# A change to a kernel

A Trainium2 kernel in Tile for eight cores. Each change is traced through the code before it is run; then its result is given, and at the end why.

## The inputs

From the reference program:

~~~python
D_MODEL = 1024
BATCH = 1
SEQ = 2048
DEPTH = 1
EPS = 1e-6
D_MIX = D_MODEL
POOL_WINDOWS = (2, 4, 8, 16)
POOL_GROUPS = 4
D_POOL = D_MIX // 4
POOL_GROUP_DIM = D_POOL // POOL_GROUPS
D_SSD = D_MIX // 2
SSD_HEAD_DIM = 64
SSD_HEADS = D_SSD // SSD_HEAD_DIM
SSD_GROUPS = 2
SSD_STATE = 128
SSD_CONV = 4
SSD_CHUNK = 128
D_SSD_XBC = D_SSD + 2 * SSD_GROUPS * SSD_STATE
D_MLSTM = D_MIX // 4
MLSTM_HEAD_DIM = 64
MLSTM_HEADS = D_MLSTM // MLSTM_HEAD_DIM
MLSTM_CONV = 4
MLSTM_CHUNK = 128
D_FF = 2816
FFN_CONV = 3
IN_SIZES = (D_POOL, D_SSD, D_SSD_XBC, SSD_HEADS, 2 * D_MLSTM, D_MLSTM, D_MLSTM, MLSTM_HEADS, MLSTM_HEADS)
IN_COLS = D_POOL + D_SSD + D_SSD_XBC + SSD_HEADS + 4 * D_MLSTM + 2 * MLSTM_HEADS
kernel_name = "hybrid_pool_ssd_mlstm_convffn"
_first_inputs = setup_float32
_narrow_inputs = setup_float32
~~~

The reference program's inputs, by name, type and shape, before any split over the cores:

~~~text
x: bfloat16 [1, 2048, 1024]
pre_mix_norm: bfloat16 [1, 1024]
w_in: bfloat16 [1, 1024, 2832]
pool_w: bfloat16 [1, 4, 64, 64]
pool_b: bfloat16 [1, 256]
pool_scale: bfloat16 [1, 256]
ssd_conv_w: bfloat16 [1, 4, 1024]
ssd_conv_b: bfloat16 [1, 1024]
ssd_dt_bias: bfloat16 [1, 8]
ssd_a_log: bfloat16 [1, 8]
ssd_d: bfloat16 [1, 8]
ssd_norm: bfloat16 [1, 512]
mlstm_conv_w: bfloat16 [1, 4, 512]
mlstm_conv_b: bfloat16 [1, 512]
mlstm_i_bias: bfloat16 [1, 4]
mlstm_f_bias: bfloat16 [1, 4]
mlstm_norm: bfloat16 [1, 256]
w_out: bfloat16 [1, 1024, 1024]
post_mix_norm: bfloat16 [1, 1024]
pre_ffn_norm: bfloat16 [1, 1024]
ffn_w_up: bfloat16 [1, 1024, 5632]
ffn_conv_w: bfloat16 [1, 3, 5632]
ffn_conv_b: bfloat16 [1, 5632]
ffn_w_down: bfloat16 [1, 2816, 1024]
post_ffn_norm: bfloat16 [1, 1024]
~~~

## The kernel

This version passes the check below. Parts that the changes do not touch are left out, as marked.

~~~python
import numpy as np
import ml_dtypes
import concourse.bass as bass
from concourse import mybir
from concourse.kernels.custom_comms.mesh import tile_mesh_allgather_device
from concourse.replica_groups import get_cc_xor_peer_info
F32 = mybir.dt.float32
BF = mybir.dt.bfloat16
AF = mybir.ActivationFunctionType
OP = mybir.AluOpType
AX = mybir.AxisListType
PSUM = bass.MemoryType.PSUM
GROUPS = [list(range(8))]
EPS = 1e-6
NEG = -1e30
NFF = 22
def input_shard_spec():
    return {}
NP = 5
LAG = 5
def exchange(tc, dst, src, after=None):
    with tc.collective(replica_groups=GROUPS, shared_outs=[dst], sems=1) as cc:
        (sem,) = cc.sems
        inc = cc.remote_dma_broadcast_einops(dst, src, remote_sem=sem, repeat="R p f -> S p R f")
        if after is not None:
            with tc.issue_after(cc.last_trigger.ins):
                after()
        cc.wait_inc(sem, inc, acquire=[dst])
# ... lines 29 to 62 left out
def kernel(tc, ins, outs):
# ... lines 64 to 71 left out
    with (
        tc.tile_pool(name="keep", bufs=1) as keep,
        tc.tile_pool(name="wup", bufs=3) as wup,
        tc.tile_pool(name="jkp", bufs=3) as jkp,
        tc.tile_pool(name="psA", bufs=4, space=PSUM) as psA,
        tc.tile_pool(name="psB", bufs=2, space=PSUM) as psB,
        tc.tile_pool(name="psI", bufs=2, space=PSUM) as psI,
    ):
        def pa():
            return psA.tile([128, 512], F32, name="pa")
        def pb():
            return psB.tile([128, 512], F32, name="pb")
        def pi():
            return psI.tile([128, 512], F32, name="pi")
        warm = keep.tile([128, 512], BF, name="warm")
        nc.vector.memset(warm[:], 0.0)
        epst = keep.tile([128, 1], F32, name="epst")
        nc.vector.memset(epst[:], EPS)
        mhalf = keep.tile([128, 1], F32, name="mhalf")
        nc.vector.memset(mhalf[:], -0.5)
        def rsq(out_ap, in_ap, n):
            np_ = in_ap.shape[0]
            nc.scalar.activation(out=out_ap, in_=in_ap, func=AF.Ln, scale=1.0 / n, bias=epst[0:np_, :])
            nc.scalar.activation(out=out_ap, in_=out_ap, func=AF.Exp, scale=-0.5)
# ... lines 96 to 98 left out
        x_sb = keep.tile([128, 2, 1024], BF, name="x_sb")
        xh = keep.tile([16, 1024], BF, name="xh")
        per = keep.tile([128, 64], F32, name="per")
        cf = keep.tile([128, 384], F32, name="cf")
        cb = keep.tile([128, 256], BF, name="cb")
        csel = keep.tile([128, 1536], BF, name="csel")
        st = keep.tile([60, 128], BF, name="st")
        stb = keep.tile([18, 128], BF, name="stb")
        stf = keep.tile([88, 2, 128], BF, name="stf")
        smr = keep.tile([1, 32], BF, name="smr")
        pw = keep.tile([128, 2, 128], BF, name="pw")
        nc.vector.memset(pw[:], 0.0)
        npm = keep.tile([128, 1024], BF, name="npm")
        npf = keep.tile([128, 1024], BF, name="npf")
# ... lines 113 to 116 left out
        st0 = keep.tile([8, 128], BF, name="st0")
# ... lines 118 to 123 left out
        identb, maskneg = cb[:, 0:128], cb[:, 128:256]
        identf, trif, onesf = cf[:, 0:128], cf[:, 128:256], cf[:, 256:384]
        offs = {}
        def load_rows(tile, eng, names):
            r = 0
            for nm, n in names:
                a = ins[nm]
                src = a[0, :, :].rearrange("k (n f) -> (k n) f", f=128) if len(a.shape) == 3 else a[0, :].rearrange("(n f) -> n f", f=128)
                eng.dma_start(out=tile[r:r + n, :], in_=src)
                offs[nm] = r
                r += n
# ... lines 135 to 139 left out
        mhold = keep.tile([1, 128], BF, name="mhold")
        nc.vector.memset(mhold[:], 1.0)
        sm = keep.tile([128, 32], BF, name="sm")
        yT = keep.tile([128, 8, 256], BF, name="yT")
        prm = keep.tile([128, 60], F32, name="prm")
        prn = keep.tile([128, 18], F32, name="prn")
        prm0 = keep.tile([128, 8], F32, name="prm0")
        prf = keep.tile([128, 2, 88], F32, name="prf")
        wo = keep.tile([128, 8, 1024], BF, name="wo")
        mw = keep.tile([128, 2, 1024], BF, name="mw")
        sq2 = keep.tile([128, 2, 8], F32, name="sq2")
        sc = keep.tile([128, 2, 8], F32, name="sc")
        dgx = keep.tile([128, 2, 2, 128], BF, name="dgx")
        ss = keep.tile([128, 4], F32, name="ss")
        selh = keep.tile([16, 8, 16], BF, name="selh")
        def PN(nm, i):
            return prn[:, offs[nm] + i:offs[nm] + i + 1]
        def P(nm, i):
            return prm[:, offs[nm] + i:offs[nm] + i + 1]
        with tc.tile_pool(name="ph1", bufs=1) as ph, tc.tile_pool(name="wk1", bufs=2) as wk:
            w_in = ins["w_in"][0, :, :].rearrange("(k p) c -> p k c", p=128)
            w1b = ph.tile([128, 8, 264], BF, name="w1b")
            w2c = ph.tile([128, 8, 264], BF, name="w2c")
            w1a = [ph.tile([128, 8, 256], BF, name="w1a%d" % i) for i in range(3)]
            w2 = ph.tile([128, 8, 768], BF, name="w2")
            w3 = ph.tile([128, 8, 768], BF, name="w3")
# ... lines 166 to 184 left out
            def load_up(j, eng):
                t = wup.tile([128, 8, 2, 256], BF, name="wu")
                wu.append(t)
                return [eng.dma_start(out=t[:, :, s, :], in_=wur[:, :, s * 2816 + j * 256:s * 2816 + (j + 1) * 256]) for s in range(2)]
            def gated(dma, gate):
                tc.add_manual_dep(dma.ins, gate.ins.name,
                                  mybir.DependencyInfo(mybir.DependencyClass.Sync, mybir.DependencyReason.DATA),
                                  reason="bulk loads behind an exchange")
            def load_first(gate):
                for kk in (0, 4):
                    gated(nc.sync.dma_start(out=wo[:, kk:kk + 4, :], in_=wor[:, kk:kk + 4, :]), gate)
                gated(nc.sync.dma_start(out=npm[:], in_=ins["post_mix_norm"][0:1, :].to_broadcast([128, 1024])), gate)
                for j in range(3):
                    for d_ in load_up(j, nc.sync):
                        gated(d_, gate)
                nc.sync.dma_start(out=npf[:], in_=ins["post_ffn_norm"][0:1, :].to_broadcast([128, 1024]))
            start_order = tc.manual_schedule(engines={mybir.EngineType.DVE, mybir.EngineType.PE})
            start_order.__enter__()
            jall = ph.tile([128, 3, 1024], BF, name="jall", tag="recv")
            junk, junk2, junk3 = jall[:, 0, :], jall[:, 1, :], jall[0:16, 2, :]
            nc.vector.memset(ss[:], 1.0)
            R = ph.tile([128, 3, 12], F32, name="R")
            nc.vector.memset(R[:, 2, :], 0.0)
            E2 = ph.tile([128, 2, 12, 12], F32, name="E2")
            nc.vector.memset(E2[:], 0.0)
            coef = ph.tile([128, 12], F32, name="coef")
# ... lines 211 to 214 left out
            rs = ph.tile([128, 4], F32, name="rs")
# ... lines 216 to 218 left out
            dg = ph.tile([128, 3, 128], BF, name="dg")
            pz = pi()
            def keep_warm(n, src=None, p=None):
                for _ in range(n):
                    nc.tensor.matmul((pz if p is None else p)[:], lhsT=warm[:, 0:128], rhs=warm[:] if src is None else src, start=True, stop=True)
            keep_warm(13)
            tp = psB.tile([128, 512], BF, name="pb")
# ... lines 226 to 229 left out
            hT = ph.tile([128, 8, 272], BF, name="hT")
            def transposed(t):
                for kk in (0, 4):
                    p_ = pa()
                    for k in range(4):
                        nc.tensor.matmul(p_[:, k * 128:(k + 1) * 128], lhsT=x_sb[:, t, (kk + k) * 128:(kk + k + 1) * 128],
                                         rhs=dg[:, t, :], start=True, stop=True)
                    nc.vector.tensor_tensor(
                        out=hT[:, kk:kk + 4, 16 + t * 128:16 + (t + 1) * 128],
                        in0=p_[:].rearrange("p (k t) -> p k t", k=4),
                        in1=prm0[:, kk:kk + 4].unsqueeze(2).to_broadcast([128, 4, 128]), op=OP.mult)
            transposed(0)
            nc.vector.tensor_scalar(out=dg[0:16, 2, 0:16], in0=identb[0:16, 0:16], scalar1=rs[0:16, 2:3],
                                    scalar2=per[0:16, 48:49], op0=OP.mult, op1=OP.mult)
            transposed(1)
            keep_warm(4)
            ph_ = pb()
            for k in range(8):
                nc.tensor.matmul(ph_[:, k * 16:(k + 1) * 16], lhsT=xh[:, k * 128:(k + 1) * 128],
                                 rhs=dg[0:16, 2, 0:16], start=True, stop=True)
            nc.vector.tensor_tensor(out=hT[:, :, 0:16], in0=ph_[:, 0:128].rearrange("p (k t) -> p k t", k=8),
                                    in1=prm0[:, 0:8].unsqueeze(2).to_broadcast([128, 8, 16]), op=OP.mult)
            pg = pb()
            for t in range(2):
# ... lines 254 to 259 left out
            pg0 = pb()
            nc.tensor.matmul(pg0[:, 0:32], lhsT=mhold[:], rhs=smr[:], start=True, stop=True)
            nc.vector.tensor_copy(sm[:], pg0[:, 0:32])
            nc.scalar.activation(out=coef[:, 0:8], in_=sm[:, 16:24], func=AF.Exp)
            pgv = pg[:, 0:32].rearrange("p (t c) -> p t c", t=2)
            G = ph.tile([128, 2, 12], F32, name="G")
            nc.vector.tensor_tensor(out=G[:, :, 0:8], in0=pgv[:, :, 0:8],
                                    in1=sm[:, 0:8].unsqueeze(1).to_broadcast([128, 2, 8]), op=OP.add)
            nc.vector.scalar_tensor_tensor(out=G[:, :, 8:12], in0=pgv[:, :, 12:16], scalar=-1.0,
                                           in1=sm[:, 8:12].unsqueeze(1).to_broadcast([128, 2, 4]),
                                           op0=OP.mult, op1=OP.subtract)
            li = ph.tile([128, 2, 4], F32, name="li")
            nc.vector.tensor_tensor(out=li[:], in0=pgv[:, :, 8:12],
                                    in1=sm[:, 12:16].unsqueeze(1).to_broadcast([128, 2, 4]), op=OP.add)
            tp = psB.tile([128, 512], BF, name="pb")
            nc.tensor.transpose(tp[:, 0:60], st[:], identb[0:60, 0:60])
            nc.vector.tensor_copy(prm[:], tp[:, 0:60])
            nc.vector.tensor_scalar_mul(coef[:, 0:8], coef[:, 0:8], -1.0)
            start_order.__exit__(None, None, None)
            nc.vector.tensor_tensor(out=selh[:], in0=identb[0:16, 0:16].unsqueeze(1).to_broadcast([16, 8, 16]),
                                    in1=per[0:16, 56:64].unsqueeze(2).to_broadcast([16, 8, 16]), op=OP.mult)
            def rows_of(src, n, nm):
                s3 = ph.tile([128, 2, 3 * n], BF, name=nm + "s")
                ra = ph.tile([128, 2, n], F32, name=nm + "a")
                rb = ph.tile([128, 2, n], F32, name=nm + "b")
# ... lines 285 to 289 left out
                tp = psB.tile([128, 512], BF, name="pb")
                for t in range(2):
                    nc.tensor.transpose(tp[0:3 * n, t * 128:(t + 1) * 128], s3[:, t, :], identb)
                rw = ph.tile([128, 512], BF, name=nm)
                nc.gpsimd.memset(rw[:], 0.0)
                nc.vector.tensor_copy(rw[0:3 * n, :].rearrange("p (t b c) -> p t b c", t=2, b=2),
                                      tp[0:3 * n, 0:256].rearrange("p (t c) -> p t c", t=2).unsqueeze(2).to_broadcast([3 * n, 2, 2, 128]))
                return rw
            def decays(p_, sel, rw, inter, intra, bias0, bias1, ibias):
                nc.tensor.matmul(p_[:], lhsT=sel, rhs=rw[:], start=True, stop=False)
                nc.tensor.matmul(p_[:].rearrange("p (b c) -> p b c", c=128)[:, 1:4:2, :], lhsT=identb,
                                 rhs=maskneg.unsqueeze(1).to_broadcast([128, 2, 128]), start=False, stop=True)
                kw_ = {} if ibias is None else {"bias": ibias}
                nc.scalar.activation(out=inter, in_=p_[:].rearrange("p (b c) -> p b c", c=128)[:, 0:4:2, :], func=AF.Exp, **kw_)
                nc.scalar.activation(out=intra[:, 0:256], in_=p_[:, 128:384], func=AF.Exp, bias=bias0)
                return nc.scalar.activation(out=intra[:, 256:384], in_=p_[:, 384:512], func=AF.Exp, bias=bias1)
            def proj_T(wt, c, ncols):
                p_ = pa()
                for k in range(8):
                    nc.tensor.matmul(p_[:, 0:ncols], lhsT=wt[:, k, c:c + 128], rhs=hT[:, k, 272 - ncols:272],
                                     start=(k == 0), stop=(k == 7))
                return p_
            def conv(p_, wn, bn, tile_i, ntile, acc):
                nc.scalar.activation(out=acc, in_=p_[:, 3:259], func=AF.Identity,
                                     scale=P(wn, 3 * ntile + tile_i), bias=P(bn, tile_i))
                for k in (2, 1, 0):
                    nc.vector.scalar_tensor_tensor(out=acc, in0=p_[:, k:k + 256], scalar=P(wn, k * ntile + tile_i),
                                                   in1=acc, op0=OP.mult, op1=OP.add)
            xbcT = ph.tile([128, 8, 256], BF, name="xbcT")
            qkT = ph.tile([128, 2, 256], BF, name="qkT")
            qz = ph.tile([128, 4, 256], BF, name="qz")
            nc.gpsimd.memset(qz[:], 0.0)
            Pm = ph.tile([128, 8, 384], BF, name="Pm")
            CE = ph.tile([128, 8, 2, 128], BF, name="CE")
            acc6 = ph.tile([128, 8, 256], F32, name="acc6")
            def cx(i):
                conv(proj_T(w1a[i // 2], (i % 2) * 128, 259), "ssd_conv_w", "ssd_conv_b", i, 8, acc6[:, i, :])
            def ck(i):
                conv(proj_T(w2, i * 128, 259), "mlstm_conv_w", "mlstm_conv_b", i, 4, acc6[:, 4 + i, :])
            def dec(h):
                decays(pi(), csel[:, h * 128:(h + 1) * 128], rowsA, CE[:, h, :, :], Pm[:, h, :],
                       nA[:, 0, h:h + 1], nA[:, 1, h:h + 1], None)
            with tc.high_priority():
                sp = ph.tile([128, 2, 12], F32, name="sp")
                nG = ph.tile([128, 2, 12], F32, name="nG")
# ... lines 335 to 339 left out
            with tc.high_priority():
                nc.vector.tensor_tensor(out=R[:, 0:2, :], in0=sp[:], in1=coef[:].unsqueeze(1).to_broadcast([128, 2, 12]), op=OP.mult)
                pc = pb()
                nc.tensor.matmul(pc[:, 0:36], lhsT=trif, rhs=R[:].rearrange("p a b -> p (a b)"), start=True, stop=False,
                                 skip_group_check=True)
                nc.tensor.matmul(pc[:, 12:36].rearrange("p (a b) -> p a b", a=2), lhsT=onesf, rhs=R[:, 0:1, :].to_broadcast([128, 2, 12]),
                                 start=False, stop=False, skip_group_check=True)
                nc.tensor.matmul(pc[:, 24:36], lhsT=onesf, rhs=R[:, 1, :], start=False, stop=True, skip_group_check=True)
                cs = ph.tile([128, 3, 12], F32, name="cs")
                nc.vector.tensor_copy(cs[:], pc[:, 0:36].rearrange("p (a b) -> p a b", a=3))
                dAt = ph.tile([128, 2, 8], F32, name="dAt")
                nc.vector.tensor_tensor(out=dAt[:], in0=cs[:, 2:3, 0:8].to_broadcast([128, 2, 8]), in1=cs[:, 0:2, 0:8], op=OP.subtract)
                eW = ph.tile([128, 2, 8], F32, name="eW")
                nc.scalar.activation(out=eW[:], in_=dAt[:], func=AF.Exp)
                nA = ph.tile([128, 2, 8], F32, name="nA")
                nc.vector.tensor_scalar_mul(nA[:], cs[:, 0:2, 0:8], -1.0)
                rowsA = rows_of(cs[:, 0:2, 0:8], 8, "rowsA")
                gt = ph.tile([128, 2, 4], F32, name="gt")
# ... lines 358 to 361 left out
                grow = ph.tile([4, 256], F32, name="grow")
                nc.vector.tensor_copy(grow[:], pt[0:4, 0:256])
                mrow = ph.tile([4, 256], F32, name="mrow")
                nc.vector.tensor_tensor_scan(out=mrow[:], data0=grow[:], data1=grow[:], initial=-3e38, op0=OP.max, op1=OP.max)
                dm = ph.tile([4, 4], F32, name="dm")
                nc.vector.tensor_scalar_mul(dm[:], identf[0:4, 0:4], mrow[0:4, 255:256])
                pt = pb()
                for t in range(2):
                    nc.tensor.transpose(pt[:, t * 4:(t + 1) * 4], mrow[:, t * 128:(t + 1) * 128], identf[0:4, 0:4])
                nc.tensor.matmul(pt[:, 8:12], lhsT=onesf[0:4, :], rhs=dm[:], start=True, stop=True)
                mt = ph.tile([128, 3, 4], F32, name="mt")
                nc.vector.tensor_copy(mt[:], pt[:, 0:12].rearrange("p (a b) -> p a b", a=3))
            sds = ph.tile([1, 16], F32, name="sds")
            rds = ph.tile([1, 8, 16], F32, name="rds")
            with tc.high_priority():
                nc.vector.tensor_copy(sds[:, 0:12], cs[0:1, 2, :])
                nc.vector.tensor_copy(sds[:, 12:16], mt[0:1, 2, :])
# ... lines 379 to 381 left out
            with tc.high_priority():
                wl = ph.tile([128, 2, 4], F32, name="wl")
                nc.vector.tensor_tensor(out=wl[:], in0=gt[:], in1=mt[:, 2:3, :].to_broadcast([128, 2, 4]), op=OP.subtract)
                eS = ph.tile([128, 2, 8], F32, name="eS")
# ... lines 386 to 397 left out
            acc4 = ph.tile([128, 4, 256], F32, name="acc4")
            def cc_(i):
                conv(proj_T(w1b, (i - 6) * 128, 259), "ssd_conv_w", "ssd_conv_b", i, 8, acc4[:, i - 6, :])
            def cq(i):
                conv(proj_T(w2, i * 128, 259), "mlstm_conv_w", "mlstm_conv_b", i, 4, acc4[:, 2 + i, :])
# ... lines 403 to 407 left out
            va = ph.tile([128, 2, 4, 65], BF, name="va")
            nc.vector.memset(va[:, :, :, 64:65], 1.0)
            to = ph.tile([128, 2, 256], BF, name="to")
            p_ = pa()
            for t in range(2):
                for k in range(8):
# ... lines 414 to 417 left out
            Bt = ph.tile([128, 2, 2, 128], BF, name="Bt")
            X = ph.tile([128, 2, 512], BF, name="X")
            Xd = ph.tile([128, 2, 512], BF, name="Xd")
            kw = ph.tile([128, 2, 256], BF, name="kw")
            tps = []
            with tc.high_priority():
                for t in range(2):
                    tp = psB.tile([128, 1024], BF, name="pb")
                    tps.append(tp)
                    for i in range(2):
                        nc.tensor.transpose(tp[:, 512 + i * 128:512 + (i + 1) * 128], xbcT[:, 4 + i, t * 128:(t + 1) * 128], identb)
                    for i in range(4):
                        nc.tensor.transpose(tp[:, i * 128:(i + 1) * 128], xbcT[:, i, t * 128:(t + 1) * 128], identb)
                    for i in range(2):
                        nc.tensor.transpose(tp[:, 768 + i * 128:768 + (i + 1) * 128], qkT[:, i, t * 128:(t + 1) * 128], identb)
                    nc.vector.tensor_tensor(out=Xd[:, t, :].rearrange("p (h e) -> p h e", h=8),
                                            in0=tp[:, 0:512].rearrange("p (h e) -> p h e", h=8),
                                            in1=eS[:, t, :].unsqueeze(2).to_broadcast([128, 8, 64]), op=OP.mult)
                    nc.scalar.activation(out=Bt[:, t, :, :], in_=tp[:, 512:768].rearrange("p (g n) -> p g n", g=2), func=AF.Copy)
                    nc.vector.tensor_tensor(out=kw[:, t, :].rearrange("p (h e) -> p h e", h=4),
                                            in0=tp[:, 768:1024].rearrange("p (h e) -> p h e", h=4),
                                            in1=wl[:, t, :].unsqueeze(2).to_broadcast([128, 4, 64]), op=OP.mult)
                sendf = ph.tile([128, 321], F32, name="sendf")
                send = sendf[:].bitcast(BF)
                recvf = ph.tile([128, 8, 321], F32, name="recvf", tag="recv")
# ... lines 443 to 460 left out
            pt = pi()
            nc.tensor.matmul(pt[:, 0:128], lhsT=onesf[0:1, :], rhs=rds[:].rearrange("p r f -> p (r f)"), start=True, stop=True)
            if True:
                tot = ph.tile([128, 8, 16], F32, name="tot")
                nc.vector.tensor_copy(tot[:], pt[:, 0:128].rearrange("p (r f) -> p r f", r=8))
                nc.vector.tensor_tensor(out=E2[:, 0, 0:8, :], in0=tot[:, :, 0:12], in1=per[:, 0:8].unsqueeze(2).to_broadcast([128, 8, 12]), op=OP.mult)
                for n, sh in enumerate((1, 2, 4)):
                    nc.vector.tensor_tensor(out=E2[:, 1 - n % 2, 0:8, :], in0=E2[:, n % 2, 0:8, :], in1=E2[:, n % 2, sh:8 + sh, :], op=OP.add)
                E = E2[:, 1]
                LW = ph.tile([128, 8, 12], F32, name="LW")
                nc.vector.tensor_tensor(out=LW[:], in0=E[:, 1:9, :], in1=per[:, 8:16].unsqueeze(2).to_broadcast([128, 8, 12]), op=OP.add)
                nc.vector.tensor_tensor(out=tot[:, :, 12:16], in0=tot[:, :, 12:16], in1=tot[:, :, 8:12], op=OP.add)
                nc.vector.tensor_tensor(out=LW[:, :, 8:12], in0=LW[:, :, 8:12], in1=tot[:, :, 12:16], op=OP.add)
                pm = ph.tile([128, 4], F32, name="pm")
                nc.vector.tensor_reduce(out=pm[:], in_=LW[:, :, 8:12].rearrange("p j h -> p h j"), axis=AX.X, op=OP.max)
                nc.vector.tensor_tensor(out=pm[:], in0=pm[:], in1=E[:, 0, 8:12], op=OP.max)
                M = ph.tile([128, 2, 4], F32, name="M")
                nc.vector.tensor_tensor(out=M[:], in0=mt[:, 0:2, :], in1=pm[:].unsqueeze(1).to_broadcast([128, 2, 4]), op=OP.max)
                rowsM = rows_of(M[:], 4, "rowsM")
                nc.vector.tensor_tensor(out=LW[:, :, 8:12], in0=LW[:, :, 8:12], in1=pm[:].unsqueeze(1).to_broadcast([128, 8, 4]), op=OP.subtract)
                emt = ph.tile([128, 2, 4], F32, name="emt")
                nc.vector.scalar_tensor_tensor(out=emt[:], in0=cs[:, 0:2, 8:12], scalar=-1.0, in1=M[:], op0=OP.mult, op1=OP.subtract)
            for t in range(2):
                nc.vector.tensor_tensor(out=X[:, t, :].rearrange("p (h e) -> p h e", h=8),
                                        in0=tps[t][:, 0:512].rearrange("p (h e) -> p h e", h=8),
                                        in1=sp[:, t, 0:8].unsqueeze(2).to_broadcast([128, 8, 64]), op=OP.mult)
            tp = psB.tile([128, 512], BF, name="pb")
            nc.tensor.transpose(tp[:, 176:194], stb[:], identb[0:18, 0:18])
            nc.vector.tensor_copy(prn[:], tp[:, 176:194])
            nc.scalar.activation(out=xbcT[:, 6:8, :], in_=acc4[:, 0:2, :], func=AF.Silu)
            SS = ph.tile([128, 2, 384], BF, name="SS")
            for g in range(2):
                p_ = pa()
                nc.tensor.matmul(p_[:, 0:256], lhsT=xbcT[:, 4 + g, 0:128], rhs=xbcT[:, 6 + g, 0:256], start=True, stop=True)
                nc.tensor.matmul(p_[:, 256:384], lhsT=xbcT[:, 4 + g, 128:256], rhs=xbcT[:, 6 + g, 128:256], start=True, stop=True)
                nc.scalar.activation(out=SS[:, g, :], in_=p_[:, 0:384], func=AF.Copy)
            nc.gpsimd.tensor_tensor(out=CE[:, 0:4, :, :].rearrange("p h t c -> p h (t c)"),
# ... lines 498 to 505 left out
            wSM = ph.tile([128, 8, 12], BF, name="wSM")
            nc.scalar.activation(out=wSM[:], in_=LW[:], func=AF.Exp)
            nc.scalar.activation(out=emt[:], in_=emt[:], func=AF.Exp)
            pool4 = ph.tile([128, 7, 272], F32, name="pool4")
# ... lines 510 to 519 left out
            dec(5)
            p_ = pa()
            for t in range(2):
                for k in range(8):
# ... lines 524 to 526 left out
            sz = ph.tile([128, 2, 512], BF, name="sz")
            def zgate(t):
                p_ = pa()
                for k in range(8):
                    nc.tensor.matmul(p_[:], lhsT=hT[:, k, 16 + t * 128:16 + (t + 1) * 128], rhs=w3[:, k, 256:768],
                                     start=(k == 0), stop=(k == 7))
                zt = wk.tile([128, 512], BF, name="zt")
                nc.scalar.activation(out=zt[:], in_=p_[:], func=AF.Tanh, scale=0.5)
                nc.vector.scalar_tensor_tensor(out=sz[:, t, :], in0=zt[:], scalar=1.0, in1=p_[:], op0=OP.add, op1=OP.mult)
# ... lines 536 to 545 left out
            Qm = ph.tile([128, 4, 384], BF, name="Qm")
            EM = ph.tile([128, 4, 2, 128], BF, name="EM")
            def mdec(h):
                last_ = decays(pi(), csel[:, (8 + h) * 128:(9 + h) * 128], rowsM, EM[:, h, :, :], Qm[:, h, :],
                       gt[:, 0, h:h + 1], gt[:, 1, h:h + 1], pm[:, h:h + 1])
                i = h // 2
                p2 = pa()
                nc.tensor.matmul(p2[:, 0:256], lhsT=qkT[:, i, 0:128], rhs=qz[:, h, 0:256], start=True, stop=True)
                nc.tensor.matmul(p2[:, 256:384], lhsT=qkT[:, i, 128:256], rhs=qz[:, h, 128:256], start=True, stop=True)
                nc.vector.scalar_tensor_tensor(out=Qm[:, h, :], in0=p2[:, 0:384], scalar=0.125, in1=Qm[:, h, :],
                                               op0=OP.mult, op1=OP.mult)
                return last_
# ... lines 558 to 561 left out
            with tc.high_priority(60):
                tmpM = ph.tile([128, 7, 130], BF, name="tmpM")
                wM2 = ph.tile([128, 8, 2], BF, name="wM2")
# ... lines 565 to 567 left out
                for q in range(2):
                    ps_ = slice(q * 64, q * 64 + 64)
                    nc.vector.tensor_tensor(
                        out=tmpM[ps_, :, :].rearrange("p j (e i) -> p j e i", i=2),
                        in0=recv[ps_, 0:7, 512:642].rearrange("p j (e i) -> p j e i", i=2),
                        in1=wM2[ps_, 0:7, :].unsqueeze(2).to_broadcast([64, 7, 65, 2]),
                        op=OP.mult)
                pM = pb()
                for j in range(7):
                    nc.tensor.matmul(pM[:, 0:130], lhsT=identb, rhs=tmpM[:, j, :], start=(j == 0), stop=(j == 6))
                prevM = ph.tile([128, 130], BF, name="prevM")
                tmpS = ph.tile([128, 7, 512], BF, name="tmpS", tag="acc6")
                pS = pb()
                for j in range(7):
                    nc.vector.tensor_tensor(out=tmpS[:, j, :].rearrange("p (e h) -> p e h", h=8),
                                            in0=recv[:, j, 0:512].rearrange("p (e h) -> p e h", h=8),
                                            in1=wSM[:, j, 0:8].unsqueeze(1).to_broadcast([128, 64, 8]), op=OP.mult)
                    nc.tensor.matmul(pS[:], lhsT=identb, rhs=tmpS[:, j, :], start=(j == 0), stop=(j == 6))
                prevS = ph.tile([128, 512], BF, name="prevS")
            nc.scalar.activation(out=prevM[:].rearrange("p (i e) -> p i e", i=2), in_=pM[:, 0:130].rearrange("p (e i) -> p i e", i=2), func=AF.Copy, scale=0.125)
# ... lines 588 to 594 left out
            bs = ph.tile([128, 2], F32, name="bs")
            nc.vector.tensor_tensor(out=bs[:], in0=prn[:, offs["pool_b"]:offs["pool_b"] + 2],
                                    in1=prn[:, offs["pool_scale"]:offs["pool_scale"] + 2], op=OP.mult)
            pl = ph.tile([128, 2, 256], BF, name="pl")
            for i in range(2):
                gated(nc.vector.scalar_tensor_tensor(out=pl[:, i, :], in0=s4[:, i, 16:272], scalar=per[:, 49 + i:50 + i],
                                               in1=u[:, i, 16:272], op0=OP.mult, op1=OP.subtract), gates[0])
                p_ = pa()
                nc.tensor.matmul(p_[:, 0:256], lhsT=pw[:, i, :], rhs=pl[:, i, :], start=True, stop=True)
                nc.scalar.activation(out=yT[:, i, :], in_=p_[:, 0:256], func=AF.Identity, scale=PN("pool_scale", i), bias=bs[:, i:i + 1])
            Im = [pi(), pi()]
            for t in (1, 0):
                ts = slice(t * 128, (t + 1) * 128)
                for h in range(4):
                    o_ = Im[t][:, h * 65:(h + 1) * 65]
                    nc.tensor.matmul(o_, lhsT=Qm[:, h, ts], rhs=va[:, 0, h, :], start=(h == 0), stop=False, skip_group_check=True)
                    if t == 1:
                        nc.tensor.matmul(o_, lhsT=Qm[:, h, 256:384], rhs=va[:, 1, h, :], start=False, stop=False, skip_group_check=True)
            for t in (1, 0):
                for h in range(4):
                    nc.tensor.matmul(Im[t][:, h * 65:(h + 1) * 65], lhsT=EM[:, h, t, :], rhs=prevM[:, (h // 2) * 65:(h // 2 + 1) * 65],
                                     start=False, stop=(h == 3), skip_group_check=True)
            gsq = ph.tile([128, 2, 2, 4, 64], F32, name="gsq", tag="acc4")
            g_, sq = gsq[:, 0], gsq[:, 1]
            den = ph.tile([128, 2, 4], F32, name="den")
# ... lines 620 to 625 left out
            dD = ph.tile([128, 4, 128], BF, name="dD")
            nc.gpsimd.tensor_tensor(out=dD[:].rearrange("p j (a e) -> p j a e", a=2),
                                    in0=identb.rearrange("p (a e) -> p a e", a=2).unsqueeze(1).to_broadcast([128, 4, 2, 64]),
                                    in1=sm[:, 24:32].rearrange("p (j a) -> p j a", a=2).unsqueeze(3).to_broadcast([128, 4, 2, 64]),
                                    op=OP.mult)
            ys = ph.tile([128, 2, 512], BF, name="ys")
            ssy = ph.tile([128, 2], F32, name="ssy")
            def ssd_out(t):
                p_ = pa()
                for i in range(4):
                    nc.tensor.matmul(p_[:, i * 128:(i + 1) * 128], lhsT=xbcT[:, i, t * 128:(t + 1) * 128], rhs=dD[:, i, :],
                                     start=(i == 0), stop=False, skip_group_check=True)
                for h in range(8):
                    o_ = p_[:, h * 64:(h + 1) * 64]
                    hs_ = slice(h * 64, (h + 1) * 64)
                    nc.tensor.matmul(o_, lhsT=Pm[:, h, t * 128:(t + 1) * 128], rhs=X[:, 0, hs_],
                                     start=False, stop=False, skip_group_check=True)
                    if t == 1:
                        nc.tensor.matmul(o_, lhsT=Pm[:, h, 256:384], rhs=X[:, 1, hs_],
                                         start=False, stop=False, skip_group_check=True)
                for h in range(8):
                    nc.tensor.matmul(p_[:, h * 64:(h + 1) * 64], lhsT=CE[:, h, t, :], rhs=prevS[:, h * 64:(h + 1) * 64],
                                     start=False, stop=(h == 7), skip_group_check=True)
                nc.vector.scalar_tensor_tensor(out=ys[:, t, :], in0=p_[:], scalar=0.5, in1=sz[:, t, :], op0=OP.mult, op1=OP.mult)
                jk = wk.tile([128, 512], BF, name="jk")
                nc.scalar.activation(out=jk[:], in_=ys[:, t, :], func=AF.Square, accum_out=ssy[:, t:t + 1])
                rsy = wk.tile([128, 1], F32, name="rsy")
                rsq(rsy[:], ssy[:, t:t + 1], 512)
                dgy = wk.tile([128, 128], BF, name="dgy")
                nc.vector.tensor_scalar_mul(dgy[:], identb, rsy[:])
                p_ = pa()
                for i in range(4):
                    nc.tensor.matmul(p_[:, i * 128:(i + 1) * 128], lhsT=ys[:, t, i * 128:(i + 1) * 128], rhs=dgy[:], start=True, stop=True)
                nc.vector.tensor_tensor(out=yT[:, 2:6, t * 128:(t + 1) * 128], in0=p_[:].rearrange("p (i c) -> p i c", i=4),
                                        in1=prn[:, offs["ssd_norm"]:offs["ssd_norm"] + 4].unsqueeze(2).to_broadcast([128, 4, 128]),
                                        op=OP.mult)
            ssd_out(1)
            dd = ph.tile([128, 3, 8], F32, name="dd")
            denf = den[:].rearrange("p t h -> p (t h)")
            nc.vector.scalar_tensor_tensor(out=dd[:, 0, :], in0=denf, scalar=-1.0, in1=denf, op0=OP.mult, op1=OP.max)
            nc.vector.tensor_tensor(out=dd[:, 0, :], in0=dd[:, 0, :], in1=emt[:].rearrange("p t h -> p (t h)"), op=OP.max)
            nc.vector.reciprocal(out=dd[:, 0, :], in_=dd[:, 0, :])
            nc.vector.tensor_reduce(out=dd[:, 1, :], in_=sq.rearrange("p t h e -> p (t h) e"), axis=AX.X, op=OP.add)
            for _ in range(2):
                nc.vector.tensor_tensor(out=dd[:, 1, :], in0=dd[:, 1, :], in1=dd[:, 0, :], op=OP.mult)
            rsq(dd[:, 2, :], dd[:, 1, :], 64)
            nc.vector.scalar_tensor_tensor(out=dd[:, 2, :], in0=dd[:, 2, :], scalar=0.5, in1=dd[:, 0, :], op0=OP.mult, op1=OP.mult)
            hm = ph.tile([128, 2, 256], BF, name="hm")
            def mlstm_out(t):
                nc.vector.tensor_tensor(out=hm[:, t, :].rearrange("p (h e) -> p h e", h=4), in0=g_[:, t, :, :],
                                        in1=dd[:, 2, t * 4:t * 4 + 4].unsqueeze(2).to_broadcast([128, 4, 64]), op=OP.mult)
                tp = psA.tile([128, 512], BF, name="pa")
                for i in range(2):
                    nc.tensor.transpose(tp[:, i * 128:(i + 1) * 128], hm[:, t, i * 128:(i + 1) * 128], identb)
                nc.vector.tensor_tensor(out=yT[:, 6:8, t * 128:(t + 1) * 128], in0=tp[:, 0:256].rearrange("p (i c) -> p i c", i=2),
                                        in1=prn[:, offs["mlstm_norm"]:offs["mlstm_norm"] + 2].unsqueeze(2).to_broadcast([128, 2, 128]),
                                        op=OP.mult)
            mlstm_out(1)
            pz = pb()
            ssd_out(0)
            mlstm_out(0)
        with tc.tile_pool(name="ph3", bufs=1) as p3, tc.tile_pool(name="wk3", bufs=3) as wk:
            wd = p3.tile([128, NFF, 1024], BF, name="wd")
            wdr = ins["ffn_w_down"][0, :, :].rearrange("(k p) c -> p k c", p=128)
            h2 = p3.tile([128, 8, 258], BF, name="h2")
            x1 = p3.tile([128, 2, 1024], F32, name="x1")
            ub = p3.tile([128, NP, 2, 258], F32, name="ub")
            pm_ = {1: [pb(), pb()], 0: [pi(), pi()]}
            nf = offs["pre_ffn_norm"]
            def mm(t, n):
                for k in range(8):
                    nc.tensor.matmul(pm_[t][n][:], lhsT=yT[:, k, t * 128:(t + 1) * 128], rhs=wo[:, k, n * 512:(n + 1) * 512],
                                     start=(k == 0), stop=(k == 7))
            def half(t, n):
                sl = slice(n * 512, (n + 1) * 512)
                jk = jkp.tile([128, 512], BF, name="jk")
                nc.scalar.activation(out=jk[:], in_=pm_[t][n][:], func=AF.Square, accum_out=sq2[:, t, n:n + 1])
                nc.vector.tensor_tensor(out=mw[:, t, sl], in0=pm_[t][n][:], in1=npm[:, sl], op=OP.mult)
                jk = jkp.tile([128, 512], BF, name="jk")
                nc.vector.scalar_tensor_tensor(out=jk[:], in0=mw[:, t, sl], scalar=2.0, in1=x_sb[:, t, sl],
                                               op0=OP.mult, op1=OP.mult, accum_out=sq2[:, t, 2 + n:3 + n])
            def half2(t, n):
                jk = jkp.tile([128, 512], BF, name="jk")
                nc.scalar.activation(out=jk[:], in_=mw[:, t, n * 512:(n + 1) * 512], func=AF.Square, accum_out=sq2[:, t, 4 + n:5 + n])
            def stat1(t):
                q, s = sq2[:, t, :], sc[:, t, :]
                nc.vector.tensor_tensor(out=s[:, 0:3], in0=q[:, 0:6:2], in1=q[:, 1:6:2], op=OP.add)
                rsq(s[:, 3:4], s[:, 0:1], 1024)
                nc.vector.scalar_tensor_tensor(out=s[:, 4:5], in0=s[:, 2:3], scalar=s[:, 3:4], in1=s[:, 1:2], op0=OP.mult, op1=OP.add)
                nc.vector.scalar_tensor_tensor(out=s[:, 4:5], in0=s[:, 4:5], scalar=s[:, 3:4], in1=ss[:, t:t + 1], op0=OP.mult, op1=OP.add)
                nc.vector.tensor_scalar(out=s[:, 4:5], in0=s[:, 4:5], scalar1=0.0, scalar2=None, op0=OP.max)
            def stat2(t):
                s = sc[:, t, :]
                rsq(s[:, 5:6], s[:, 4:5], 1024)
                nc.vector.tensor_scalar_mul(dgx[:, t, 0, :], identb, s[:, 5:6])
                nc.vector.tensor_scalar(out=dgx[:, t, 1, :], in0=identb, scalar1=s[:, 5:6], scalar2=s[:, 3:4], op0=OP.mult, op1=OP.mult)
            def trans(t):
                cols = slice(2 + t * 128, 2 + (t + 1) * 128)
                for kk in (4, 0):
                    p_ = pa()
                    for k in range(4):
                        ks = slice((kk + k) * 128, (kk + k + 1) * 128)
                        nc.tensor.matmul(p_[:, k * 128:(k + 1) * 128], lhsT=x_sb[:, t, ks], rhs=dgx[:, t, 0, :], start=True, stop=False)
                        nc.tensor.matmul(p_[:, k * 128:(k + 1) * 128], lhsT=mw[:, t, ks], rhs=dgx[:, t, 1, :], start=False, stop=True)
                    if t:
                        nc.vector.tensor_tensor(out=hc[:, 2 * kk:2 * kk + 8].rearrange("p (k c) -> p k c", k=4),
                                                in0=p_[:].rearrange("p (k c) -> p k c", k=4)[:, :, 126:128],
                                                in1=prn[:, nf + kk:nf + kk + 4].unsqueeze(2).to_broadcast([128, 4, 2]), op=OP.mult)
                    if kk:
                        for k in range(4):
                            nc.scalar.activation(out=h2[:, kk + k, cols], in_=p_[:, k * 128:(k + 1) * 128], func=AF.Copy,
                                                 scale=prn[:, nf + kk + k:nf + kk + k + 1])
                    else:
                        nc.vector.tensor_tensor(out=h2[:, 0:4, cols], in0=p_[:].rearrange("p (k c) -> p k c", k=4),
                                                in1=prn[:, nf:nf + 4].unsqueeze(2).to_broadcast([128, 4, 128]), op=OP.mult)
            def up(j, s, c0, c1):
                p_ = pa()
                for k in range(8):
                    nc.tensor.matmul(p_[:, 0:c1 - c0], lhsT=wu[j // 2][:, k, s, (j % 2) * 128:(j % 2) * 128 + 128], rhs=h2[:, k, c0:c1], start=(k == 0), stop=(k == 7))
                return p_
            gate = []
            def up_late(j):
                for s in range(2):
                    p_ = up(j, s, 130, 258)
                    gate.append(nc.scalar.activation(out=ub[:, j, s, 130:258], in_=p_[:, 0:128], func=AF.Copy))
            hs = p3.tile([16, 64], F32, name="hs")
            hr = p3.tile([16, 8, 64], F32, name="hr")
            hrb = hr[:].bitcast(BF)
            hc = p3.tile([128, 16], BF, name="hc")
            mm(1, 0)
            mm(1, 1)
            mm(0, 0)
            mm(0, 1)
            half(1, 0)
            half2(1, 0)
            half(1, 1)
            half2(1, 1)
            pz = pa()
            keep_warm(3, mw[:, 1, 512:1024], pz)
            with tc.high_priority():
                stat1(1)
            half(0, 0)
            with tc.high_priority():
                stat2(1)
            half2(0, 0)
            half(0, 1)
            with tc.high_priority():
                trans(1)
            half2(0, 1)
            p_ = psA.tile([128, 512], BF, name="pa")
            with tc.high_priority():
                nc.tensor.transpose(p_[0:16, 0:128], hc[:], identb)
                nc.vector.tensor_copy(hs[:].bitcast(BF), p_[0:16, 0:128])
            exchange(tc, hr[:], hs[:])
            stat1(0)
            up_late(0)
            for j in range(0, NFF, 2):
                jj = j // 2 + 3
                if jj < NFF // 2:
                    for d_ in load_up(jj, nc.sync):
                        gated(d_, gate[0])
                gated(nc.sync.dma_start(out=wd[:, j:j + 2, :], in_=wdr[:, j:j + 2, :]), gate[0])
            up_late(1)
            stat2(0)
            nc.scalar.preload_act_table_set("gelu_apprx_tanh_and_others")
            up_late(2)
            trans(0)
            for j in range(3, NP):
                up_late(j)
            p_ = pa()
            for r_ in range(8):
                nc.tensor.matmul(p_[:, 0:16], lhsT=hrb[:, r_, :], rhs=selh[:, r_, :], start=(r_ == 0), stop=(r_ == 7))
            nc.vector.tensor_copy(h2[:, :, 0:2], p_[:, 0:16].rearrange("p (k c) -> p k c", k=8))
            tp = psB.tile([128, 512], BF, name="pb")
            nc.tensor.transpose(tp[:, 0:88], stf[:, 0, :], identb[0:88, 0:88])
            nc.tensor.transpose(tp[:, 88:176], stf[:, 1, :], identb[0:88, 0:88])
            gated(nc.vector.tensor_copy(prf[:], tp[:, 0:176].rearrange("p (a b) -> p a b", a=2)), gate[0])
            act_order.__exit__(None, None, None)
            aT = p3.tile([128, NFF, 256], BF, name="aT")
            gels = []
            pd0 = [pb(), pb()]
            pd1 = [pi()]
            def fw(k, col):
                idx = k * 44 + col if k < 3 else 132 + col
                return prf[:].rearrange("p a b -> p (a b)")[:, idx:idx + 1]
            def down(j, t, pd):
                for n in range(2):
                    nc.tensor.matmul(pd[n][:], lhsT=aT[:, j, t * 128:(t + 1) * 128], rhs=wd[:, j, n * 512:(n + 1) * 512],
                                     start=(j == 0), stop=(j == NFF - 1))
            pe_order = tc.manual_schedule(engines={mybir.EngineType.PE})
            pe_order.__enter__()
            for j in range(NFF):
                cv = []
                for s in range(2):
                    if j < NP:
                        p_ = up(j, s, 0, 130)
                        nc.scalar.activation(out=ub[:, j, s, 0:130], in_=p_[:, 0:130], func=AF.Copy)
# ... lines 823 to 826 left out
                    acc = wk.tile([128, 256], F32, name="facc%d" % s)
# ... lines 828 to 832 left out
                gl = wk.tile([128, 256], F32, name="gl")
# ... lines 834 to 836 left out
                if j >= LAG:
                    down(j - LAG, 0, pd0)
            last = [pa(), pa()]
            for d_, a_, w_ in ((pd1[0], 0, 512), (last[0], 512, 256), (last[1], 768, 256)):
                for j in range(NFF):
# ... lines 842 to 847 left out
            for t in range(2):
                gated(nc.vector.scalar_tensor_tensor(out=x1[:, t, :], in0=mw[:, t, :], scalar=sc[:, t, 3:4], in1=x_sb[:, t, :],
                                                     op0=OP.mult, op1=OP.add), gels[8 + 4 * t])
            pieces = (((0, 512), (512, 512)), tuple((c, 256) for c in range(0, 1024, 256)))
            frs = [[p3.tile([128, 8, w_], BF, name="fr%d%d" % (t, a_))[:] for a_, w_ in pieces[t]] for t in range(2)]
            with tc.collective(replica_groups=GROUPS, shared_outs=frs[0] + frs[1], sems=6) as cc:
                rsems = list(cc.sems)
                for t, pd in ((0, ((pd0[0], 0, 512), (pd0[1], 512, 512))),
                              (1, ((pd1[0], 0, 512), (last[0], 512, 256), (last[1], 768, 256)))):
                    s4_ = p3.tile([128, 8], F32, name="fs%d" % t)
                    fo = p3.tile([128, 1024], BF, name="fo%d" % t)
                    ft = wk.tile([128, 1024], F32, name="ft", bufs=2)
                    nc.vector.memset(s4_[:, 0:1], EPS)
                    for n, (d_, a_, w_) in enumerate(pd):
                        sl = slice(a_, a_ + w_)
                        jk = jkp.tile([128, 512], BF, name="jk")
                        nc.scalar.activation(out=jk[:, 0:w_], in_=d_[:, 0:w_], func=AF.Square, scale=1.0 / 32, accum_out=s4_[:, 4 + n:5 + n])
                        nc.vector.tensor_tensor(out=s4_[:, n + 1:n + 2], in0=s4_[:, n:n + 1], in1=s4_[:, 4 + n:5 + n], op=OP.add)
                        nc.vector.tensor_tensor(out=ft[:, sl], in0=d_[:, 0:w_], in1=npf[:, sl], op=OP.mult)
                    n = len(pd)
                    nc.gpsimd.tensor_tensor(out=s4_[:, 7:8], in0=s4_[:, n:n + 1], in1=mhalf[:], op=OP.pow)
                    fr = frs[t]
                    ov = out[0, :, :].rearrange("(r t p) d -> p r t d", r=8, t=2)[:, :, t, :]
                    for n, (a_, w_) in enumerate(pieces[t]):
                        sl = slice(a_, a_ + w_)
                        nc.vector.scalar_tensor_tensor(out=fo[:, sl], in0=ft[:, sl], scalar=s4_[:, 7:8], in1=x1[:, t, sl], op0=OP.mult, op1=OP.add)
                        sem = rsems[2 * t + n]
                        for arm in tc.SwitchCoreId([mybir.EngineType.Pool], n=128):
                            rank = arm.logical % 8
                            if rank:
                                to0 = get_cc_xor_peer_info(arm.logical, rank)
                                cc.remote_dma(fr[n][:, rank, :], fo[:, sl], remote_sem=sem, pid=to0.peer_pid,
                                              routing_id=to0.peer_routing_id, dma_engine_mask=to0.peer_dma_mask)
                            else:
# ... lines 882 to 884 left out
                                cc.wait_inc(sem, inc, acquire=[fr[n]])
                    with tc.If(pid == 0):
                        nc.sync.dma_start(out=ov[:, 0, :], in_=fo[:])
                        for n, (a_, w_) in enumerate(pieces[t]):
                            nc.sync.dma_start(out=ov[:, 1:8, a_:a_ + w_], in_=fr[n][:, 1:8, :])
~~~

## The check

Each version is built for the chip and then run in the instruction-level simulator with its race detector on. The run must end, and the outputs must be finite and agree with the reference within bounds. A version can fail by a data race, a semaphore race, a deadlock, NaN or inf, wrong values, a read of memory that it has not written, or a refusal by the build. The simulator fills memory that was never written with NaN and refuses most reads of bytes that still belong to an earlier tile. Tile gives a tile its slot at its first write; tiles of one tag take their slots in the order in which the code first writes them, while other ready work may be reordered; a deadlock over slots is found when the kernel is built.

## Change 1, to the kernel above

~~~diff
--- before.py
+++ after.py
@@ -698,9 +698,9 @@
                                      start=(k == 0), stop=(k == 7))
             def half(t, n):
                 sl = slice(n * 512, (n + 1) * 512)
+                nc.vector.tensor_tensor(out=mw[:, t, sl], in0=pm_[t][n][:], in1=npm[:, sl], op=OP.mult)
                 jk = jkp.tile([128, 512], BF, name="jk")
                 nc.scalar.activation(out=jk[:], in_=pm_[t][n][:], func=AF.Square, accum_out=sq2[:, t, n:n + 1])
-                nc.vector.tensor_tensor(out=mw[:, t, sl], in0=pm_[t][n][:], in1=npm[:, sl], op=OP.mult)
                 jk = jkp.tile([128, 512], BF, name="jk")
                 nc.vector.scalar_tensor_tensor(out=jk[:], in0=mw[:, t, sl], scalar=2.0, in1=x_sb[:, t, sl],
                                                op0=OP.mult, op1=OP.mult, accum_out=sq2[:, t, 2 + n:3 + n])
@@ -727,10 +727,6 @@
                         ks = slice((kk + k) * 128, (kk + k + 1) * 128)
                         nc.tensor.matmul(p_[:, k * 128:(k + 1) * 128], lhsT=x_sb[:, t, ks], rhs=dgx[:, t, 0, :], start=True, stop=False)
                         nc.tensor.matmul(p_[:, k * 128:(k + 1) * 128], lhsT=mw[:, t, ks], rhs=dgx[:, t, 1, :], start=False, stop=True)
-                    if t:
-                        nc.vector.tensor_tensor(out=hc[:, 2 * kk:2 * kk + 8].rearrange("p (k c) -> p k c", k=4),
-                                                in0=p_[:].rearrange("p (k c) -> p k c", k=4)[:, :, 126:128],
-                                                in1=prn[:, nf + kk:nf + kk + 4].unsqueeze(2).to_broadcast([128, 4, 2]), op=OP.mult)
                     if kk:
                         for k in range(4):
                             nc.scalar.activation(out=h2[:, kk + k, cols], in_=p_[:, k * 128:(k + 1) * 128], func=AF.Copy,
@@ -756,10 +752,10 @@
             mm(1, 1)
             mm(0, 0)
             mm(0, 1)
-            half(1, 0)
-            half2(1, 0)
-            half(1, 1)
-            half2(1, 1)
+            for n in range(2):
+                with tc.high_priority(60):
+                    half(1, n)
+                half2(1, n)
             pz = pa()
             keep_warm(3, mw[:, 1, 512:1024], pz)
             with tc.high_priority():
@@ -774,6 +770,7 @@
             half2(0, 1)
             p_ = psA.tile([128, 512], BF, name="pa")
             with tc.high_priority():
+                nc.vector.tensor_copy(hc[:].rearrange("p (k c) -> p k c", k=8), h2[:, :, 256:258])
                 nc.tensor.transpose(p_[0:16, 0:128], hc[:], identb)
                 nc.vector.tensor_copy(hs[:].bitcast(BF), p_[0:16, 0:128])
             exchange(tc, hr[:], hs[:])
~~~

### Trace

1. Hunks in order.
 - Hunk 1, in `half`: the DVE multiply into `mw[:, t, sl]` moves ahead of the ACT `Square`. It touches bank `pm_[t][n]`, `npm`, `mw`, `sq2` and tag `jk` (3 slots).
 - Hunk 2, in `trans`: the `hc` write from `p_[..., 126:128]` goes, for `kk` = 4 and 0.
 - Hunk 3: the calls for t=1 become a loop over `n`, with `half(1, n)` inside `tc.high_priority(60)`.
 - Hunk 4: one DVE `tensor_copy` writes `hc` from `h2[:, :, 256:258]` ahead of the transpose into `p_[0:16, 0:128]`.

2. Hunk 1, values. The multiply reads `pm_[t][n]` and `npm[:, sl]`. The `Square` reads `pm_[t][n]` and writes `jk` and `sq2[:, t, n:n + 1]`. The second DVE instruction reads `mw[:, t, sl]` and writes a second `jk` and `sq2[:, t, 2 + n:3 + n]`. Neither of the first two writes what the other reads, so swapping them leaves all values alone. The reader of `mw` still follows its writer in the code.

3. Hunk 1, bank. Could the DVE read and the ACT read of one bank now fall together? The Trainium skill's PSUM page says two engines reading the same bank and quadrant collide, reads against reads included. The kernel does not order them by hand. Tile tracks bank overlap and serializes two engines on one bank of a tensor, and that tracking follows the traced order. So the pair is ordered multiply then `Square`, where it was `Square` then multiply. The four banks of `pm_` are separate tiles, `[pb(), pb()]` and `[pi(), pi()]`. The race is closed by tracking.

4. Hunk 1, new wait. `Square(1,0)` now follows a multiply that needs `npm`. Does `npm` depend on something after that `Square`? Its load is `gated(nc.sync.dma_start(out=npm[:], ...), gate)` in `load_first(gate)`. The call is in a left-out line, but the gate's reason is "bulk loads behind an exchange", and the `wo` loads carry the same gate in the same function. The matmuls of `mm` read `wo` before any `Square` can read `pm_`. So whatever `npm` waits for, `wo` waits for as well, and the new edge adds no waiting on a later instruction. `act_order` is entered in left-out lines; its exit is printed after this region. If it holds ACT to code order, `Square(1,0)` heads this group, and its multiply needs nothing from a later ACT instruction.

5. Tag `jk`, by hand. Creation order over the loop:
 - n=0: A (ACT `Square`), B (DVE), C (ACT, `half2`).
 - n=1: D (ACT), E (DVE), F (ACT).
 - Then `half(0, 0)` gives G, H; `half2(0, 0)` gives I; and so on.
 With 3 slots, D, E and F each take a slot that an earlier `jk` has freed. The tile order is unchanged by hunk 1, because the moved multiply writes no `jk`. No `jk` is read after its single write, so each slot frees when its writer ends.

6. Hunk 3: can priority 60 pull D or E ahead of C and lock? Tiles of a tag are first written in code order, so D waits for C. C is `half2(1, 0)`, which needs only `mw[:, 1, 0:512]`, written by the multiply of n=0. That multiply needs `pm_[1][0]` and `npm`. E on DVE waits for C and D on ACT; D needs the multiply of n=1, which comes before E and has no `jk`. The chain is multiply(0), A, B, C, multiply(1), D, E, F, and each wait points backward. No cycle forms, even with DVE free to run multiply(1) early.

7. Hunk 3, sequence. The loop issues `half(1,0)`, `half2(1,0)`, `half(1,1)`, `half2(1,1)`, exactly the removed four calls, so an ACT order by code is unchanged apart from the new edge. `n` becomes a name in the kernel's scope; `half`, `half2`, `mm` and `rsq` take `n` as a parameter, and later loops bind it again before use. `tc.high_priority(60)` already appears around `tmpM`. `stat1(1)` reads `q[:, 0:6:2]` and `q[:, 1:6:2]`, columns 0 to 5, all of which are still written by `half` and `half2`.

8. Hunks 2 and 4, index check. Old: for `kk`=4, `hc[:, 8:16]` received chunks 4 to 7, tokens 126 and 127; for `kk`=0, `hc[:, 0:8]` received chunks 0 to 3. So `hc` column 2k+c is chunk k, token 126+c. New: `hc[:].rearrange("p (k c) -> p k c", k=8)` gives column 2k+c, from `h2[:, k, 256 + c]`. For t=1, `cols = slice(130, 258)`, so token 126 sits at 130+126=256 and token 127 at 257. First k=0 gives columns 0, 1; middle k=4 gives 8, 9; last k=7 gives 14, 15. The mapping agrees.

9. Values. Old `hc` was PSUM times `prn[:, nf + k]`, rounded to BF. `h2` is a BF tile holding the same product: for `kk`=4 through ACT `Copy` with `scale=prn[...]`, for `kk`=0 through the DVE multiply. Any last-bit difference between engines is at BF rounding level, and the consumer `h2` of the next core's halo is BF anyway. Both tiles are BF, so the copy casts nothing.

10. Who writes `h2[:, :, 256:258]` before the copy? `trans(1)` precedes it in the code, with both `kk` trips writing chunks 4..7 and 0..3 over `cols`. The later `trans(0)` writes 2:130 and the halo copy writes 0:2, so neither touches 256:258. Tile makes the copy wait for the four ACT copies and the DVE multiply. All 16 columns of `hc` are written before the transpose reads them, so nothing unwritten is read.

11. New wait through ACT. The kk=4 copies come, in code order, after `Square` of `half(0, 1)`, which now waits for multiply(0,1) on DVE. That multiply needs `pm_[0][1]` and `npm` only. Could the high-priority `hc` copy sit at the head of DVE ahead of multiply(0,1), blocking it? An order that put it there would place it before instructions it depends on through ACT; the scheduler issues ready work and the copy becomes ready only after the ACT copies. The DVE part of `act_order`, if any, would be code order, where multiply(0,1) also comes first.

12. Tag `pa`. First writes in code order: `pz` (keep_warm), kk=4, kk=0, then `p_` for the transpose, then `up_late(0)`. Removing `hc` only removes a reader of the two `trans` tiles, so they free no later. `p_` is first written by the transpose, which now waits for `h2`; `up_late` waits for `h2` columns 130:258 anyway. The psA count of 4 is filled by these with releases that all point backward.

13. Legality. The copy is SBUF to SBUF on DVE, starting at partition 0, shape [128, 8, 2] on both sides. The start in `h2` is byte 512 of the row, aligned to 2. The transpose and the `hs` copy are as they were, and the exchange still reads `hs` after its write.

14. Weighing. No changed index, value or unwritten byte was found, and each new wait points backward in code order. The riskiest new access is the read of `h2[:, :, 256:258]`; it is closed by `cols = slice(2 + t * 128, 2 + (t + 1) * 128)` with t=1 and both `kk` trips ahead of it. The residual doubt is the unseen extent of `act_order` beside the new multiply-before-`Square` edge. The forecast is that the version passes.

Verdict before the run: it passes the check (chance of passing: 90 in 100).

### Result

The version passed the check.

## Why change 1 passed

A near version was refused by the build:

~~~text
AssertionError: matmul: the stationary operand (lhsT) lowers to [[2064, 128], [258, 8], [1, 2]], which must be a [K, M] pattern with exactly one free dimension (got 3 dims including the partition dim); slice or rearrange lhsT so its free dims merge (the compiler back end: "RHS AP can only have one free dimension")
~~~

From that version to this one:

~~~diff
--- before.py
+++ after.py
@@ -748,4 +748,5 @@
             hr = p3.tile([16, 8, 64], F32, name="hr")
             hrb = hr[:].bitcast(BF)
+            hc = p3.tile([128, 16], BF, name="hc")
             mm(1, 0)
             mm(1, 1)
@@ -768,7 +769,8 @@
                 trans(1)
             half2(0, 1)
-            p_ = pa()
+            p_ = psA.tile([128, 512], BF, name="pa")
             with tc.high_priority():
-                nc.tensor.matmul(p_[0:16, 0:128], lhsT=h2[:, :, 256:258], rhs=identb, start=True, stop=True)
+                nc.vector.tensor_copy(hc[:].rearrange("p (k c) -> p k c", k=8), h2[:, :, 256:258])
+                nc.tensor.transpose(p_[0:16, 0:128], hc[:], identb)
                 nc.vector.tensor_copy(hs[:].bitcast(BF), p_[0:16, 0:128])
             exchange(tc, hr[:], hs[:])
~~~

The place most likely to break is the new way of collecting the two halo tokens. They now come from `h2[:, :, 256:258]`, a view that skips through `h2`: 258 elements between chunks, two elements in each. The near version passed that view straight to the PE as `lhsT`. The build refused it, since it lowers to `[[2064, 128], [258, 8], [1, 2]]` and a stationary operand must have exactly one free dimension. That rule comes from the message.

Here `nc.vector.tensor_copy(hc[:].rearrange("p (k c) -> p k c", k=8), h2[:, :, 256:258])` lets DVE walk the strided view, and the PE gets `hc[:]`, a dense [128, 16] tile with one free dimension. The output `p_` is now a BF tile, like `hc` and `identb`, so the transpose writes its input's type.

The order of values holds: `hc` column 2k+c takes `h2[:, k, 256 + c]`, and `cols` for t=1 is 130 to 258, so these are tokens 126 and 127, written by both `kk` trips of `trans(1)` before the copy in code order. The multiply moved ahead of `Square` reads the same bank and shares no written bytes with it; Tile serializes the pair.

On a chip. No chip run of this version is shown, and a pass in the simulator leaves that open.

The trace in hindsight. One clause of step 7 is false: `n` does not become a name in the kernel's scope by this change, since `for n, sh in enumerate((1, 2, 4))` already binds it there; nothing in the verdict rests on that clause. Steps 8 and 10 decided it: the mapping of `hc` columns and the full writing of 256:258. Step 13 checked the copy's legality and covered the PE operand with "The transpose and the `hs` copy are as they were", which is true; the point the near version fails on, the one free dimension of `hc[:]` as stationary operand, was not stated. Step 4 rested on left-out lines for the call of `load_first` and the entry of `act_order`, and step 11 partly on how the scheduler issues ready work. The pass settles, for the build and the simulator, the doubt about `act_order` beside the new multiply-before-`Square` edge: no deadlock was found.

To carry over. When a change feeds the PE from a slice of a larger tile, count the free dimensions that `lhsT` lowers to: a view whose free dimensions do not merge into one can be copied to a dense tile first, and that copy must follow every writer of the slice.
